# Hybrid layer: gated recurrent heads, gated convolutions, seven-product block projections

A Trainium2 kernel in Tile, and a series of changes to it. Each change is traced through the code, then its result is given.

The kernel normalises the tokens into fp16 high and low parts, `h_hi` and `h_lo`, and runs a list of windows: 32 for the heads, four for the first convolution block, 14 for pairs of convolution columns. Each window issues its units' matmuls on TensorE, and `tick` spreads the window's other steps between them. Weights are loaded into three `stage` slots by `next_w`, which `free` limits; a deferred `rest` later splits them into `whi` and `wlo` tiles, and for a pair also into one of two `e` tiles. Pair windows use `seven`, a block product with seven multiplications, while `w_out` is turned into the `Wd` tensors that `load_wo` brings back for the output projection. Tile's dependencies and its slots, given per tag in the order of first writes, order all of this.

## The inputs

The reference program's inputs, by name, type and shape:

~~~text
x: float32 [1, 2048, 1024]
c: float32 [1, 1024]
ctx: float32 [1, 256, 1024]
c_ctx: float32 [1024]
norm_w: float32 [1, 1024]
w_ada: float32 [1, 1024, 3072]
b_ada: float32 [1, 3072]
w_in: float32 [1, 1024, 9216]
hg_lb_logits: float32 [2, 2, 1024]
hg_onorm_w: float32 [1, 128]
conv_w: float32 [1, 3, 1024]
w_out: float32 [1, 2048, 1024]
final_norm_w: float32 [1024]
~~~

## The kernel

This version passes the check below. Parts that the changes do not touch are left out, as marked.

~~~python
from contextlib import ExitStack
import numpy as np
import concourse.bass as bass
import concourse.tile as tile
from concourse import mybir
from concourse._compat import with_exitstack
F32 = mybir.dt.float32
F16 = mybir.dt.float16
BF16 = mybir.dt.bfloat16
I32 = mybir.dt.int32
U8 = mybir.dt.uint8
AF = mybir.ActivationFunctionType
ALU = mybir.AluOpType
PSUM = bass.MemoryType.PSUM
DRAM = bass.MemoryType.DRAM
P = 128
D = 1024
KT = D // P
SEQ = 2048
CTX = 256
NT = SEQ + CTX
GW = 512
NG = SEQ // GW
NCH = GW // P
HEADS = 8
HG = HEADS * P
NLEV = 7
NSUB = 5
SB = 32
GRID = 64
EPS = 1e-6
Q_, V_, ZF_, ZB_, GATE_ = range(5)
EXP_UNIT = 8388608.0
def sub(t, off, dims):
    return bass.AP(t.tensor, t.offset + off, [list(t.ap[0])] + [list(d) for d in dims])
@with_exitstack
def hybrid_layer(ctx: ExitStack, tc, x, c, cx, c_ctx, norm_w, w_ada, b_ada, w_in, lbl, onorm_w, conv_w,
                 w_out, fnorm_w, masks, ident_d, sel_d, out):
    nc = tc.nc
    V, S, G, PE, SY = nc.vector, nc.scalar, nc.gpsimd, nc.tensor, nc.sync
    cp = ctx.enter_context(tc.tile_pool(name="cp", bufs=1))
    sp = ctx.enter_context(tc.tile_pool(name="sp", bufs=8))
    wp = ctx.enter_context(tc.tile_pool(name="wp", bufs=6))
    hp = ctx.enter_context(tc.tile_pool(name="hp", bufs=1))
    rp = ctx.enter_context(tc.tile_pool(name="rp", bufs=10))
    scg = tc.tile_pool(name="scp", bufs=2, side="right")
    scp = scg.__enter__()
    qpg = tc.tile_pool(name="qp", bufs=2)
    qp = qpg.__enter__()
    dp = ctx.enter_context(tc.tile_pool(name="dp", bufs=1, space=DRAM))
    pj = ctx.enter_context(tc.tile_pool(name="pj", bufs=2, space=PSUM))
    pa = ctx.enter_context(tc.tile_pool(name="pa", bufs=3, space=PSUM))
    px = ctx.enter_context(tc.tile_pool(name="px", bufs=3, space=PSUM))
    yT = [dp.tile([P, 2 * HEADS, GW], F32, name=f"yT{g}", tag=f"yT{g}") for g in range(NG)]
    def pj_t(nm):
        return pj.tile([P, 512], F32, tag="pj", name=nm)
    def pa_t(nm):
        return pa.tile([P, 512], F32, tag="pa", name=nm)
    def px_t(nm):
        return px.tile([P, 512], F32, tag="px", name=nm)
    def ring(nm):
        return rp.tile([P, GW], F32, tag="ring", name=nm)
    def q_tile(nm):
        return qp.tile([P, 2, GW], F32, tag="Q", name=nm, bufs=6)
    def f_tile(nm):
        return scp.tile([P, 2, GW], F32, tag="f", name=nm)
    def k_tile(nm):
        return scp.tile([P, 2, GW], F32, tag="K", name=nm)
    def flat(t):
        return t.rearrange("p a b -> p (a b)")
    h_hi = hp.tile([P, KT, NT], F16, name="h_hi")
    h_lo = hp.tile([P, KT, NT], F16, name="h_lo")
    junk = hp.tile([P, D], F16, name="junk")
    def rsqrt(ss, n, inv_n, nm):
        v = sp.tile([P, 16], F32, tag="rs_v", name=f"rsv_{nm}", bufs=2)[:, :n]
        y = sp.tile([P, 16], F32, tag="rs_y", name=f"rsy_{nm}", bufs=4)[:, :n]
        a = sp.tile([P, 16], F32, tag="rs_a", name=f"rsa_{nm}", bufs=2)[:, :n]
# ... lines 78 to 85 left out
    def pow2_scale(rs, nm, keep=False, room=0):
        ps = px_t(f"ss_{nm}")
        rb = sp.tile([P, 1], BF16, tag="rb", name=f"rb_{nm}", bufs=4)
        V.tensor_copy(rb, rs)
        PE.matmul(ps[:, :1], sub(rb, 0, [[0, P]]), rb, start=True, stop=True)
        if keep:
            st = cp.tile([P, 4], F32, name=f"sc_{nm}")
        else:
            st = sp.tile([P, 4], F32, tag="scale", name=f"sc_{nm}", bufs=12)
        sti = st.bitcast(I32)
        V.tensor_scalar(sti[:, 2:3], ps[:, :1].bitcast(I32), 24, None, ALU.logical_shift_right)
        V.tensor_scalar(sti[:, 0:1], sti[:, 2:3], -EXP_UNIT, (204.0 - room) * EXP_UNIT, ALU.mult, ALU.add)
        V.tensor_scalar(sti[:, 1:2], sti[:, 2:3], EXP_UNIT, (50.0 + room) * EXP_UNIT, ALU.mult, ALU.add)
        return st
    def split(st, src, hi, lo):
        S.activation(hi, src, AF.Copy, scale=st[:, 0:1])
        V.scalar_tensor_tensor(lo, src, st[:, 0:1], hi, ALU.mult, ALU.subtract)
    cc = cp.tile([P, KT, 2], F32, name="cc")
    SY.dma_start(cc[:, :, 0], c.rearrange("o (k p) -> p (o k)", p=P))
    S.dma_start(cc[:, :, 1], c_ctx.rearrange("(k p) -> p k", p=P))
    ident = cp.tile([P, P], F32, name="ident")
    nw = cp.tile([P, KT], F32, name="nw")
    bada = cp.tile([P, 2 * KT], F32, name="bada")
    ab = cp.tile([P, 2, 2, KT], F32, name="ab")
    ada = cp.tile([P, 4, 4, 2], F32, name="ada")
    sc32 = cp.tile([P, KT, 32], F32, name="sc32")
    hsc = {}
    def cond():
        sg2 = cp.tile([P, KT, 2], F32, name="sg2")
        V.memset(sc32, 0.0)
        S.activation(sg2, cc, AF.Sigmoid)
        V.tensor_tensor(sc32[:, :, 0:2], cc, sg2, ALU.mult)
# ... lines 118 to 127 left out
    def modulate_end(pada):
        ada_r = ring("ada_r")
        V.tensor_copy(ada_r, pada)
        ptr = pa_t("ada_t")
        for q in range(4):
            PE.transpose(ptr[:, q * P:(q + 1) * P], ada_r[:, q * P:(q + 1) * P], ident)
        V.tensor_tensor(ada, ptr.rearrange("p (q j m) -> p j q m", q=4, j=4)[:, :, :, 0:2],
                        sub(bada, 0, [[4, 4], [1, 4], [0, 2]]), ALU.add)
    def affine(m, room):
        adaf = ada.rearrange("p j q m -> p (j q) m")
        habs = cp.tile([P, 1], F32, name=f"habs{m}")
# ... lines 139 to 144 left out
    def norm_group(tok0, ntile, src, row0, m, nm):
        n = ntile * P
        xs = []
        ssq = sp.tile([P, 16], F32, tag="ssq", name=f"ssq_{nm}", bufs=4)
        def load(i):
            mk = q_tile if m == 0 else (f_tile, k_tile)[i]
            xt = flat(mk(f"xt_{nm}{i}"))
            (SY if i % 2 == 0 else S).dma_start(xt, src[0, row0 + i * P: row0 + (i + 1) * P, :])
            xs.append(xt)
        def square(i):
            S.activation(junk, xs[i], AF.Square, accum_out=ssq[:, i:i + 1])
        def norm():
            rstd = rsqrt(ssq[:, :ntile], ntile, 1.0 / D, nm)
            for i in range(ntile):
                V.tensor_scalar(xs[i], xs[i], rstd[:, i:i + 1], None, ALU.mult)
# ... lines 160 to 175 left out
    def load_w(col0, nm):
        w = W()
        stage = wp.tile([P, KT, P], F32, tag="stage", name=f"ws_{nm}", bufs=3)
        SY.dma_start(stage, w_in[0, :, col0:col0 + P].rearrange("(k p) n -> p k n", p=P))
        rs = sp.tile([P, 1], F32, tag="rowsum", name=f"rsum_{nm}", bufs=4)
        S.activation(junk.rearrange("p (k n) -> p k n", k=KT), stage, AF.Abs, accum_out=rs)
        def rest():
            w.st = pow2_scale(rs, nm)
            w.hi = wp.tile([P, KT, P], F16, tag="whi", name=f"wh_{nm}")
            w.lo = wp.tile([P, KT, P], F16, tag="wlo", name=f"wl_{nm}")
            split(w.st, stage, w.hi, w.lo)
        w.rest = rest
        return w
    def finish_w(w, nm):
        w.sx = sp.tile([P, 2], F32, tag="sx", name=f"sx_{nm}", bufs=10)
        for m in range(2):
            V.tensor_tensor(w.sx[:, m:m + 1], w.st[:, 1:2], hsc[m][:, 1:2], ALU.mult)
    Td = [dp.tile([P, 4, 2, KT // 2, GW], F16, name=f"Td{tp}", tag=f"Td{tp}") for tp in range(2)]
    HK = KT // 2
    def combine_steps(tp, k):
# ... lines 196 to 199 left out
        def value(nm_, kk, sl):
            r = t[nm_]
            V.tensor_tensor(r, h_hi[:, kk, sl], h_lo[:, kk, sl], ALU.add)
            return r
        def store(op, src):
            pair = rp.tile([P, 2, GW], F16, tag="ring", name=f"tp{op}_{nm}")
            S.activation(pair[:, 0], src, AF.Copy)
            V.tensor_tensor(pair[:, 1], src, pair[:, 0], ALU.subtract)
            SY.dma_start(Td[tp][:, op, :, k, :], pair)
        def buf(i):
            flush()
            return wp.tile([P, 2, GW], F32, tag="stage", name=f"tb{i}_{nm}", bufs=3)
        def one():
            b = buf(0)
            t["a"], t["b"] = b[:, 0], b[:, 1]
            a_, b_ = value("a", k, n0), value("b", k, n1)
            V.tensor_tensor(a_, b_, a_, ALU.subtract)
            store(0, a_)
        def two():
            c = buf(1)
            t["c"], t["d"] = c[:, 0], c[:, 1]
            c_ = value("c", HK + k, n1)
            V.tensor_tensor(t["b"], c_, t["b"], ALU.subtract)
            store(2, t["b"])
        def three():
            V.tensor_tensor(t["c"], t["c"], t["a"], ALU.subtract)
            store(1, t["c"])
        def four():
            d_ = value("d", HK + k, n0)
            V.tensor_tensor(d_, d_, t["c"], ALU.subtract)
            store(3, d_)
        return [one, two, three, four]
    ext = W()
    def load_pair(col0, col1, nm):
        w = W()
        stage, rs = [], []
        for i, c0 in enumerate((col0, col1)):
            sg_ = wp.tile([P, KT, P], F32, tag="stage", name=f"ws_{nm}{i}", bufs=3)
            SY.dma_start(sg_, w_in[0, :, c0:c0 + P].rearrange("(k p) n -> p k n", p=P))
            r = sp.tile([P, 1], F32, tag="rowsum", name=f"rsum_{nm}{i}", bufs=4)
            S.activation(junk.rearrange("p (k n) -> p k n", k=KT), sg_, AF.Abs, accum_out=r)
            stage.append(sg_)
            rs.append(r)
        V.tensor_tensor(rs[0], rs[0], rs[1], ALU.add)
        def rest():
            st = pow2_scale(rs[0], nm)
            ta = [wp.tile([P, KT, P], F16, tag=f"w{x_}", name=f"w{x_}a_{nm}") for x_ in ("hi", "lo")]
            tb = [wp.tile([P, KT, P], F16, tag=f"w{x_}", name=f"w{x_}b_{nm}") for x_ in ("hi", "lo")]
            ee = ext.wp2.tile([P, 2, 3 * HK, P], F16, tag="e", name=f"e_{nm}")
            te = [ee[:, 0], ee[:, 1]]
            a11, a12 = stage[0][:, :HK], stage[0][:, HK:]
            a21, a22 = stage[1][:, :HK], stage[1][:, HK:]
            s1 = rp.tile([P, HK, P], F32, tag="ring", name=f"s1_{nm}")
            split(st, stage[0], ta[0], ta[1])
            G.tensor_tensor(s1, a21, a22, ALU.add)
            split(st, a22, tb[0][:, :HK], tb[1][:, :HK])
            G.tensor_tensor(a21, a11, a21, ALU.subtract)
            split(st, s1, tb[0][:, HK:], tb[1][:, HK:])
            G.tensor_tensor(a11, s1, a11, ALU.subtract)
            split(st, a21, te[0][:, HK:2 * HK], te[1][:, HK:2 * HK])
            G.tensor_tensor(a12, a12, a11, ALU.subtract)
            split(st, a11, te[0][:, :HK], te[1][:, :HK])
            split(st, a12, te[0][:, 2 * HK:], te[1][:, 2 * HK:])
            w.ops = {}
            for i, (tile_, o) in {"A11": (ta, 0), "A12": (ta, HK), "A22": (tb, 0), "S1": (tb, HK), "S2": (te, 0),
                                  "S3": (te, HK), "S4": (te, 2 * HK)}.items():
                w.ops[i] = [x_[:, o:o + HK] for x_ in tile_]
            w.st = st
        w.rest = rest
        return w
    def small_params():
        lg = cp.tile([P, 2, 2, HEADS], F32, name="lg")
# ... lines 272 to 275 left out
        mx = cp.tile([P, 2, HEADS], F32, name="mx")
        ex = cp.tile([P, 2, 2, HEADS], F32, name="ex")
# ... lines 278 to 288 left out
    onw = cp.tile([P, 1], F32, name="onw")
    cw = cp.tile([P, 3, 8], F32, name="cw")
    lb = cp.tile([P, 2, HEADS], F32, name="lb")
    lb1 = cp.tile([P, 2, HEADS], F32, name="lb1")
    mask = qp.tile([P, NSUB, SB], U8, name="mask", bufs=1)
    def mix(t, n, B, np_, off=0):
        return sub(t, off, [[2 * B, np_], [n + B, 2], [1, B]])
    def level_k(kf, cur, n, lev):
        B = 1 << lev
        np_ = n // (2 * B)
        nb = n // B
        m = mix(kf, n, B, np_)
        V.tensor_tensor(m, m, sub(cur, nb + 1, [[2, np_], [-(nb + 1), 2], [0, B]]), ALU.mult)
    def level_q(qf, cur, n, lev):
        B = 1 << lev
        np_ = n // (2 * B)
        nb = n // B
        m = mix(qf, n, B, np_)
        V.tensor_tensor(m, m, sub(cur, 1, [[2, np_], [nb - 1, 2], [0, B]]), ALU.mult)
    def level_tot(cur, tot, tot7, n, lev, off):
        nb = n >> lev
        dst = tot7 if lev == NLEV - 1 else tot[:, off:off + nb]
        dst = sub(dst, 0, [[1, nb]])
        V.tensor_tensor(dst, sub(cur, 0, [[2, nb]]), sub(cur, 1, [[2, nb]]), ALU.mult)
        return dst, off + nb
    def new_state(nm):
        return qp.tile([P, P], F32, tag="state", name=nm, bufs=10)
    def tot7_tile(nm):
        return qp.tile([P, 2 * NCH], F32, tag="tot7", name=nm, bufs=12)
    class Seg:
        def __init__(s, hd, tok0, n, m, nm):
            s.hd, s.tok0, s.n, s.m, s.nm = hd, tok0, n, m, nm
            s.small = n < GW
            s.f = s.K = None
# ... lines 323 to 332 left out
        def value_in(s, ps, w):
            s.vT = ring(f"vT_{s.nm}")
            S.activation(s.vT[:, :s.n], ps[:, :s.n], AF.Copy, scale=w.sx[:, s.m:s.m + 1])
        def value_turn(s):
            pv = px_t(f"vt_{s.nm}")
            for ch in range(s.n // P):
                PE.transpose(pv[:, ch * P:(ch + 1) * P], s.vT[:, ch * P:(ch + 1) * P], ident)
            s.v = ring(f"v_{s.nm}")
            S.activation(s.v[:, :s.n], pv[:, :s.n], AF.Copy)
# ... lines 342 to 349 left out
        def start_levels(s):
            s.tot = ring(f"tot_{s.nm}") if s.small else scp.tile([P, 2 * GW], F32, tag="tot", name=f"tot_{s.nm}",
                                                                 bufs=1)
            s.tot7 = tot7_tile(f"tot7_{s.nm}")
            s.cur, s.off = s.f, 0
        def level_ctx(s, levs):
            for lev in levs:
                level_k(s.K, s.cur, s.n, lev)
                s.cur, s.off = level_tot(s.cur, s.tot, s.tot7, s.n, lev, s.off)
        def diag(s):
            s.start_levels()
            s.Ac = scp.tile([P, NCH, SB], F32, tag="Ac", name=f"Ac_{s.nm}")
# ... lines 362 to 369 left out
        def mixed(s, lev):
            B = 1 << lev
            n = s.n
            s.km = scp.tile([P, GW], F32, tag="km", name=f"km{lev}_{s.nm}", bufs=3)
            S.activation(sub(s.km, 0, [[2 * B, n // (2 * B)], [B, 2], [1, B]]), mix(s.K, n, B, n // (2 * B)), AF.Copy)
        def update(s, lev):
            n = s.n
            level_k(s.K, s.cur, n, lev)
            if lev + 1 < NSUB:
                s.mixed(lev + 1)
            level_q(s.qf, s.cur, n, lev)
            s.cur, s.off = level_tot(s.cur, s.tot, s.tot7, n, lev, s.off)
        def level(s, lev):
            n = s.n
            B = 1 << lev
# ... lines 385 to 428 left out
        def outer(s, i):
            pt = px_t(f"T_{s.nm}{i}")
            for ch in range(s.n // P):
                sl = slice(ch * P, (ch + 1) * P)
                PE.matmul(pt[:, sl], s.kT[i][:, sl], s.v[:, sl], start=True, stop=True)
            return pt
        def decay(s, i, ch):
            o = (1 - i) * (s.n // P) + ch
            return s.tot7[:, o:o + 1]
    class Head:
        pass
    def order(i, n):
        return list(range(n)) if i == 0 else list(range(n - 1, -1, -1))
    def context_steps(h):
# ... lines 443 to 452 left out
        def first():
            s.value_turn()
            s.start_levels()
            s.level_ctx(range(0, 3))
        return [first, lambda: s.level_ctx(range(3, NLEV)), s.key_turn, states]
    def scan_steps(h, s):
        prim = h.prim
        def states():
# ... lines 461 to 463 left out
            for ch in order(prim, NCH):
                s.Ss.append(Sp)
                Sn = new_state(f"S_{s.nm}_{ch}")
                V.scalar_tensor_tensor(Sn, Sp, s.decay(prim, ch), pp[:, ch * P:(ch + 1) * P], ALU.mult, ALU.add)
# ... lines 468 to 470 left out
            s.Ts = scp.tile([P, GW], F32, tag="Tsec", name=f"Ts_{s.nm}", bufs=5)
            S.activation(s.Ts, psec, AF.Copy)
        def outp():
# ... lines 474 to 480 left out
            S.activation(s.o, po, AF.Copy)
        return ([s.value_turn, s.diag] + [lambda lev=lev: s.level(lev) for lev in range(NSUB)]
                + [s.level5, s.level6, s.key_turn, states, outp])
    ymax = cp.tile([P, 2 * HEADS, NG], F32, name="ymax")
    def put_y(kt, g, y):
        V.tensor_reduce(ymax[:, kt, g:g + 1], y, mybir.AxisListType.X, ALU.max, apply_absolute_value=True)
        SY.dma_start(yT[g][:, kt, :], y)
    def second_steps(h, j):
        s = h.segs[-1 - j]
        sec = 1 - h.prim
        qs = (1 - sec) * GW
        def states():
            if j == 0:
                h.ssq = sp.tile([P, 16], F32, tag="ssq", name=f"ossq{h.hd}", bufs=4)
            s.Zs = []
            Sp = h.S[sec]
            for ch in order(sec, NCH):
                s.Zs.append(Sp)
                if not (j == NG - 1 and ch == order(sec, NCH)[-1]):
                    Sn = new_state(f"Z_{s.nm}_{ch}")
                    V.scalar_tensor_tensor(Sn, Sp, s.decay(sec, ch), s.Ts[:, ch * P:(ch + 1) * P], ALU.mult, ALU.add)
# ... lines 502 to 512 left out
    def head_rstd(h):
        h.rstd = rsqrt(h.ssq, 16, 1.0 / P, f"o{h.hd}")
    def gate_evac(h, j, ps, w):
        s = h.segs[-1 - j]
        s.sg = qp.tile([P, GW], F32, tag="sg", name=f"sg_{s.nm}", bufs=3)
        S.activation(s.sg, ps, AF.Sigmoid, scale=w.sx[:, 0:1])
        V.scalar_tensor_tensor(s.sg, ps, w.sx[:, 0:1], s.sg, ALU.mult, ALU.mult)
    def y_steps(h, j):
        def scale():
            s = h.segs[-1 - j]
            for ch in range(NCH):
                sl = slice(ch * P, (ch + 1) * P)
                S.activation(s.o[:, sl], s.o[:, sl], AF.Copy, scale=h.rstd[:, j * NCH + ch:j * NCH + ch + 1])
        def turn():
            s = h.segs[-1 - j]
            pt = px_t(f"oT_{s.nm}")
            for ch in range(NCH):
                sl = slice(ch * P, (ch + 1) * P)
                PE.transpose(pt[:, sl], s.o[:, sl], ident)
            y = ring(f"y_{s.nm}")
            V.scalar_tensor_tensor(y, pt, onw, s.sg, ALU.mult, ALU.mult)
            put_y(h.hd, s.tok0 // GW, y)
        return [scale, turn]
    class Conv:
        def __init__(s, b, g):
            s.b, s.g, s.nm = b, g, f"{b}_{g}"
        def c_in(s, ps, w):
            s.cg = ring(f"cg_{s.nm}")
            S.activation(s.cg, ps, AF.Copy, scale=w.sx[:, 0:1])
        def h_in(s, ps, w):
            u = ring(f"u_{s.nm}")
            V.scalar_tensor_tensor(u, ps, w.sx[:, 0:1], s.cg, ALU.mult, ALU.mult)
            s.conv(u)
        def conv(s, u):
            b = s.b
            s.cv = ring(f"cv_{s.nm}")
            S.activation(s.cv, u, AF.Copy, scale=cw[:, 1, b:b + 1])
            u3 = u.rearrange("p (r i) -> p r i", i=GRID)
# ... lines 551 to 555 left out
        def b_in(s, ps, w):
            V.scalar_tensor_tensor(s.cv, ps, w.sx[:, 0:1], s.cv, ALU.mult, ALU.mult)
        def gate(s, ps, w):
            s.sg = ring(f"csg_{s.nm}")
            S.activation(s.sg, ps, AF.Sigmoid, scale=w.sx[:, 0:1])
            V.scalar_tensor_tensor(s.sg, ps, w.sx[:, 0:1], s.sg, ALU.mult, ALU.mult)
        def finish(s):
            V.tensor_tensor(s.sg, s.sg, s.cv, ALU.mult)
            put_y(HEADS + s.b, s.g, s.sg)
        def g_in(s, ps, w):
            s.gate(ps, w)
            s.finish()
    class PairConv:
        def __init__(s, b, tp):
            s.b, s.tp = b, tp
            s.c = [Conv(b, 2 * tp), Conv(b, 2 * tp + 1)]
# ... lines 572 to 574 left out
            def through(i, raw):
                c = s.c[i]
                b = s.b
                V.scalar_tensor_tensor(raw, raw, sx, c.cg, ALU.mult, ALU.mult)
                c.conv(raw)
            def c11(ps):
                s.c[0].c_in(ps, w)
            def c21(r):
                through(0, r)
            def c22(r):
                held["h"] = r
            def c12(r):
                S.activation(r, r, AF.Copy, scale=sx)
                s.c[1].cg = r
                through(1, held["h"])
            return c11, c12, c21, c22
        def second(s, w):
            sx = w.sx[:, 0:1]
            def c11(ps):
                s.c[0].b_in(ps, w)
            def c21(r):
                s.c[0].g_in(r, w)
            def c22(r):
                s.c[1].gate(r, w)
            def c12(r):
                s.c[1].b_in(r, w)
                s.c[1].finish()
            return c11, c12, c21, c22
    def conv_right(tp):
# ... lines 604 to 606 left out
        T = ext.T[tp]
        def right(name, hl, k):
            if name == "B11":
                return hs[hl][:, k, n0]
            if name == "B21":
                return hs[hl][:, HK + k, n0]
            if name == "B22":
                return hs[hl][:, HK + k, n1]
            if name == "T1":
                return hs[hl][:, k, n1]
            return T[:, ("T2", "T3", "T4").index(name), hl, k, :]
        return right
    def seven(left, right, nk, nm, tick, c11, c12, c21, c22):
        def prod(ps, lname, name, start=True):
            hi, lo = left(lname)
            for k in range(nk):
                rh = right(name, 0, k)
                PE.matmul(ps, hi[:, k], rh, start=start and k == 0, stop=False, skip_group_check=not start)
                PE.matmul(ps, hi[:, k], right(name, 1, k), start=False, stop=False, skip_group_check=not start)
                PE.matmul(ps, lo[:, k], rh, start=False, stop=k == nk - 1, skip_group_check=not start)
                tick()
        def plus(a, b, nm_):
            r = ring(f"{nm_}_{nm}")
            V.tensor_tensor(r, a, b, ALU.add)
            return r
        a = pj_t(f"sa_{nm}")
        prod(a, "A11", "B11")
        p1 = ring(f"p1_{nm}")
        S.activation(p1, a, AF.Copy)
        b = pa_t(f"sb_{nm}")
        prod(b, "S2", "T2")
        u2 = plus(p1, b, "u2")
        prod(a, "A12", "B21", start=False)
        c11(a)
        c_ = pa_t(f"sc_{nm}")
        prod(c_, "S3", "T3")
        u3 = plus(u2, c_, "u3")
        d = pj_t(f"sd_{nm}")
        prod(d, "S1", "T1")
        c22(plus(u3, d, "c22"))
        e = pa_t(f"se_{nm}")
        prod(e, "A22", "T4")
        V.tensor_tensor(u3, u3, e, ALU.add)
        c21(u3)
        prod(d, "S4", "B22", start=False)
        V.tensor_tensor(u2, u2, d, ALU.add)
        c12(u2)
    late = W()
    late.rs = cp.tile([P, 17], F32, name="wrs")
    ext.T = {}
    pools = []
    def open_pool(nm, bufs):
        g_ = tc.tile_pool(name=nm, bufs=bufs, side="right")
        pools.append(g_)
        return g_.__enter__()
    def load_T(tp, pool):
        ext.T[tp] = pool.tile([P, 3, 2, HK, GW], F16, name=f"T{tp}", bufs=1)
        n1 = slice(tp * 2 * GW + GW, (tp + 1) * 2 * GW)
        for hl, ht in ((0, h_hi), (1, h_lo)):
            SY.dma_start(ht[:, :HK, n1], Td[tp][:, 0, hl])
        for op in (1, 2, 3):
            SY.dma_start(ext.T[tp][:, op - 1], Td[tp][:, op])
    def close_scan():
        scg.__exit__(None, None, None)
        ext.wp2 = open_pool("wp2", 2)
        load_T(0, ext.wp2)
    def close_heads():
        qpg.__exit__(None, None, None)
        ext.op = open_pool("op", 1)
        load_T(1, ext.op)
    deferred = []
    def settle(w):
        if w.rest is not None:
            rest, w.rest = w.rest, None
            rest()
    def flush():
        while deferred:
            settle(deferred.pop(0)[1])
    def wo_stage(k, nm):
        stage = wp.tile([P, D], F32, tag="stage", name=f"wos_{nm}{k}", bufs=3)
        SY.dma_start(stage, w_out[0, k * P:(k + 1) * P, :])
        return stage
    def wo_scan(k):
        S.activation(junk, wo_stage(k, "a"), AF.Abs, accum_out=late.rs[:, k:k + 1])
    def wo_scale():
        V.tensor_reduce(late.rs[:, 16:17], late.rs[:, :16], mybir.AxisListType.X, ALU.max)
        late.sc = pow2_scale(late.rs[:, 16:17], "wo", keep=True, room=1)
    OPS = ("B11", "T2", "B21", "T3", "T1", "T4", "B22")
    Wd = {o: dp.tile([P, 2, KT, GW], F16, name=f"Wd{o}", tag=f"Wd{o}") for o in OPS}
    def wo_steps(k):
        t = {}
        def store(op, src):
            pair = rp.tile([P, 2, GW], F16, tag="ring", name=f"wp{op}_{k}")
            split(late.sc, src, pair[:, 0], pair[:, 1])
            SY.dma_start(Wd[op][:, :, k, :], pair)
        def one():
            for i in range(2):
                r = ext.op.tile([P, D], F32, tag="row", name=f"wo{i}_{k}", bufs=2)
                SY.dma_start(r, w_out[0, (k + i * KT) * P:(k + i * KT + 1) * P, :])
                t[i + 1, 1], t[i + 1, 2] = r[:, :GW], r[:, GW:]
            t["t1"] = ring(f"wt1_{k}")
        def two():
            store("B11", t[1, 1])
            V.tensor_tensor(t["t1"], t[1, 2], t[1, 1], ALU.subtract)
            V.tensor_tensor(t[1, 1], t[2, 2], t["t1"], ALU.subtract)
        def three():
            store("B22", t[2, 2])
            V.tensor_tensor(t[2, 2], t[2, 2], t[1, 2], ALU.subtract)
        def four():
            store("B21", t[2, 1])
            V.tensor_tensor(t[2, 1], t[2, 1], t[1, 1], ALU.subtract)
        return [one, two, lambda: store("T1", t["t1"]), three, lambda: store("T3", t[2, 2]), four,
                lambda: store("T2", t[1, 1]), lambda: store("T4", t[2, 1])]
    def wo_at(name, hl, k):
        i = {"B11": 0, "T2": 1, "T1": 2, "T4": 3}.get(name)
        if i is not None:
            return (h_hi, h_lo)[hl][:, k, i * GW:(i + 1) * GW]
        tile_, row = {"B21": (ext.T[0], hl * KT), "B22": (ext.T[1], hl * KT), "T3": (ext.T[hl], 2 * KT)}[name]
        return sub(tile_, (row + k) * GW, [[1, GW]])
    def load_wo(name, hls=(0, 1)):
        for hl in hls:
            first_ = wo_at(name, hl, 0)
            step = wo_at(name, hl, 1).offset - first_.offset
            SY.dma_start(sub(first_, 0, [[step, KT], [1, GW]]), Wd[name][:, hl])
    def gate_steps():
        pg = []
        def part(k):
            flush()
            if k == 0:
                late.gate = ext.op.tile([P, D], F32, tag="row", name="gate_b", bufs=2)
                late.fw = ext.op.tile([P, D], F32, tag="row", name="fw", bufs=2)
                SY.dma_start(late.fw, bass.AP(fnorm_w.tensor, fnorm_w.offset, [[0, P], [1, D]]))
                pg.append(pa_t("gate_r"))
            wa = [wp.tile([P, D], F32, tag="stage", name=f"wg{k + i}", bufs=3) for i in range(2)]
            for i in range(2):
                SY.dma_start(wa[i], w_ada[0, (k + i) * P:(k + i + 1) * P, 2 * D:])
            for i in range(2):
                for j in range(2):
                    r = 64 * i + 32 * j
                    PE.matmul(pg[0][r:r + 32, :], sc32[:, k + i, :], wa[i][:, j * 512:(j + 1) * 512],
                              start=k == 0, stop=k == KT - 2)
        def end():
            sel = ring("sel")
            SY.dma_start(sel[:, :2 * P], sel_d)
            r = ring("gate_rows")
            V.tensor_copy(r, pg[0])
            for j in range(2):
                SY.dma_start(r[32 * j + 2:32 * j + 3], b_ada[:, 2 * D + j * 512: 2 * D + (j + 1) * 512])
            for j in range(2):
                pt = pa_t(f"gate{j}")
                PE.matmul(pt, sel[:, j * P:(j + 1) * P], r, start=True, stop=True)
                V.tensor_copy(late.gate[:, j * 512:(j + 1) * 512], pt)
        return [lambda k=k: part(k) for k in range(0, KT, 2)] + [end]
    windows = []
    heads = []
    def col(kind, hd):
        return kind * HG + hd * P
    for hd in range(HEADS):
        h = Head()
        h.hd, h.prim, h.segs = hd, hd % 2, []
        heads.append(h)
        h.ctx = Seg(hd, SEQ, CTX, 1, f"c{hd}")
        for i, g in enumerate(order(h.prim, NG)):
            s = Seg(hd, g * GW, GW, 0, f"{hd}_{g}")
            h.segs.append(s)
    def seg_units(h, s):
        u = [(col(ZB_, h.hd), s.tok0, s.n, lambda ps, w: s.gate_in(0, ps, w)),
             (col(ZF_, h.hd), s.tok0, s.n, lambda ps, w: s.gate_in(1, ps, w)),
             (col(V_, h.hd), s.tok0, s.n, s.value_in)]
        if not s.small:
            u.append((col(Q_, h.hd), s.tok0, s.n, s.query_in))
        return u
    def gate_unit(h, j):
        return (col(GATE_, h.hd), h.segs[-1 - j].tok0, GW, lambda ps, w: gate_evac(h, j, ps, w))
    cv0 = 5 * HG
    stretch = [("head", hd, i) for hd in range(HEADS) for i in range(NG)]
    stretch += [("conv", 0, g) for g in range(NG)]
    stretch += [("pair", b, tp) for b in range(1, 8) for tp in range(2)]
    for wi, (kind, a, i) in enumerate(stretch):
        units, chain, extra = [], [], []
        prev = None
        if kind == "head":
            h = heads[a]
# ... lines 790 to 792 left out
            if i == 1:
                chain += context_steps(h)
            prev = heads[a - 1] if a else None
        elif kind == "pair":
            pc = PairConv(a, i)
            c0 = cv0 + a * P
            units.append((("pair", c0 + 2 * 1024, c0), i, None, pc.first))
            units.append((("pair", c0 + 1024, c0 + 3 * 1024), i, None, pc.second))
        else:
            cvx = Conv(a, i)
            for j, fn in ((2, cvx.c_in), (0, cvx.h_in), (1, cvx.b_in), (3, cvx.g_in)):
                units.append((cv0 + j * 1024 + a * P, i * GW, GW, fn))
        if wi > 0 and stretch[wi - 1][0] == "head":
            _, pa_h, pi = stretch[wi - 1]
            chain += scan_steps(heads[pa_h], heads[pa_h].segs[pi])
        if prev is not None:
            if i == 1:
                units.append(gate_unit(prev, 0))
                for j in range(NG):
                    extra += second_steps(prev, j)
                extra.append(lambda prev=prev: head_rstd(prev))
            elif i == 2:
                units += [gate_unit(prev, 1), gate_unit(prev, 2)]
                extra += y_steps(prev, 0)
            elif i == 3:
                units.append(gate_unit(prev, 3))
                extra += y_steps(prev, 1) + y_steps(prev, 2)
        tail = heads[-1]
        if kind == "conv":
            if i < 3:
                units += [gate_unit(tail, j) for j in ((0,), (1, 2), (3,))[i]]
            if i == 1:
                for j in range(NG):
                    extra += second_steps(tail, j)
                extra.append(lambda: head_rstd(tail))
            elif i >= 2:
                extra += y_steps(tail, 2 * i - 4) + y_steps(tail, 2 * i - 3)
        older = None
        if kind == "head" and i == 0 and a >= 2:
            older = heads[a - 2]
        if kind == "conv" and i == 0:
            older = heads[-2]
        if older is not None:
            extra += y_steps(older, 3)
        if kind == "head" and a == 0 and i < NG - 1:
            extra += sum(norm_group((i + 1) * GW, NCH, x, (i + 1) * GW, 0, f"x{i + 1}"), []) if i else []
        if kind == "head" and a >= 2 and i % 2 == 0 and a < 6:
            extra += combine_steps((a - 2) // 2, (a % 2) * 2 + i // 2)
        if kind == "head" and a >= 6:
            n = (a - 6) * NG + i
            extra += [lambda k=k: wo_scan(k) for k in (2 * n, 2 * n + 1)]
        if kind == "pair":
            n = (a - 1) * 2 + i
            if n == 0:
                extra.append(wo_scale)
            elif n < 9:
                extra += wo_steps(n - 1)
            elif n == 10:
                extra += gate_steps()
        windows.append((units, chain, extra))
    uses = [u[0] for units, _, _ in windows for u in units]
    last = {wk: i for i, wk in enumerate(uses)}
    todo = list(dict.fromkeys(uses))
    ws = {}
    def next_w(wait=0):
        if todo:
            flush()
            wk = todo.pop(0)
            if isinstance(wk, tuple):
                ws[wk] = load_pair(wk[1], wk[2], f"p{wk[1] // P}")
            else:
                ws[wk] = load_w(wk, f"{wk // P}")
            if wait:
                deferred.append([wait, ws[wk]])
            else:
                settle(ws[wk])
    def need(wk):
        return 2 if isinstance(wk, tuple) else 1
    first = norm_group(0, NCH, x, 0, 0, "x0")
    for st in first[0]:
        st()
    cond()
    SY.dma_start(ident, ident_d)
    for st in first[1]:
        st()
    next_w()
    pada = modulate()
    SY.dma_start(bada, b_ada[0, : 2 * D].rearrange("(k p) -> p k", p=P))
    SY.dma_start(nw, norm_w.rearrange("o (k p) -> p (o k)", p=P))
    modulate_end(pada)
    affine(0, 7)
# ... lines 884 to 895 left out
    def merge_steps(a, b):
        out_, na, nb = [], len(a), len(b)
        ia = ib = 0
        while ia < na or ib < nb:
            if ib >= nb or (ia < na and ia * nb <= ib * na):
                out_.append(a[ia])
                ia += 1
            else:
                out_.append(b[ib])
                ib += 1
        return out_
    ui = 0
    free = pairs = 0
    for wi, (units, chain, extra) in enumerate(windows):
        if wi == 0:
            extra = ctx_norm[1] + ctx_norm[2] + x1_norm[1] + x1_norm[2]
        elif wi == 1:
            extra = [lambda: next_w(12)] + extra + [lambda: next_w(12)]
        steps = merge_steps(chain, extra)
        total = sum(2 * 7 * HK if u[2] is None else KT * (2 if u[2] == GW else 1) for u in units)
        pace = [0, 0]
        def tick(weight=2):
            pace[0] += weight
            for d_ in deferred:
                d_[0] -= 1
            while deferred and deferred[0][0] <= 0:
                settle(deferred.pop(0)[1])
            while pace[1] < len(steps) and pace[1] * total < pace[0] * len(steps):
                steps[pace[1]]()
                pace[1] += 1
        for wk, tok0, n, fn in units:
            w = ws[wk]
            settle(w)
            if not hasattr(w, "sx"):
                finish_w(w, f"w{ui}")
            if n is None:
                seven(w.ops.get, conv_right(tok0), HK, f"{ui}", tick, *fn(w))
            else:
                ps = pj_t(f"u{ui}")
                for k in range(KT):
                    hh = h_hi[:, k, tok0:tok0 + n]
                    PE.matmul(ps[:, :n], w.hi[:, k, :], hh, start=k == 0, stop=False)
                    PE.matmul(ps[:, :n], w.hi[:, k, :], h_lo[:, k, tok0:tok0 + n], start=False, stop=False)
                    PE.matmul(ps[:, :n], w.lo[:, k, :], hh, start=False, stop=k == KT - 1)
                    tick(2 if n == GW else 1)
                fn(ps, w)
            if last[wk] == ui:
                free += need(wk)
                pairs -= isinstance(wk, tuple)
                while todo and need(todo[0]) <= free and (not isinstance(todo[0], tuple)
                                                          or (hasattr(ext, "wp2") and pairs < 2)):
                    pairs += isinstance(todo[0], tuple)
                    free -= need(todo[0])
                    next_w(12)
            ui += 1
        while pace[1] < len(steps):
            steps[pace[1]]()
            pace[1] += 1
        if stretch[wi] == ("conv", 0, 1):
            close_scan()
        elif stretch[wi] == ("conv", 0, 3):
            close_heads()
        elif stretch[wi] == ("pair", 7, 0):
            for o in OPS[:3]:
                load_wo(o)
            load_wo("T3", (0,))
    ysc, osc = {}, {}
    def y_scale(g):
        ym = cp.tile([P, 1], F32, name=f"ym{g}")
        V.tensor_reduce(ym, ymax[:, :, g], mybir.AxisListType.X, ALU.max)
        ysc[g] = pow2_scale(ym, f"y{g}", keep=True, room=2)
        osc[g] = cp.tile([P, 1], F32, name=f"osc{g}")
        V.tensor_tensor(osc[g], ysc[g][:, 1:2], late.sc[:, 1:2], ALU.mult)
    load_wo("T3", (1,))
    for o in OPS[4:]:
        load_wo(o)
    def out_prep(t):
# ... lines 973 to 976 left out
        def load():
# ... lines 978 to 980 left out
            for i in ("11", "12", "21", "22"):
                if i == "22":
                    A[i] = ext.wp2.tile([P, KT, P], F32, tag="e", name=f"y{i}_{nm}")
                else:
                    A[i] = wp.tile([P, KT, P], F32, tag="stage", name=f"y{i}_{nm}", bufs=3)
            for i in ("11", "21", "22", "12"):
                c0, r0 = (int(i[1]) - 1) * KT, o0 + (int(i[0]) - 1) * P
                SY.dma_start(A[i], yT[g][:, c0:c0 + KT, r0:r0 + P])
        def put(name, src):
            hi = wp.tile([P, KT, P], F16, tag="whi", name=f"h{name}_{nm}")
            lo = wp.tile([P, KT, P], F16, tag="wlo", name=f"l{name}_{nm}")
            split(ysc[g], src, hi, lo)
            ops[name] = (hi, lo)
        def sums():
            s1 = A["s1"] = ext.wp2.tile([P, KT, P], F32, tag="e", name=f"s1_{nm}")
            V.tensor_tensor(s1, A["21"], A["22"], ALU.add)
            V.tensor_tensor(A["21"], A["11"], A["21"], ALU.subtract)
            V.tensor_tensor(A["11"], s1, A["11"], ALU.subtract)
            put("S2", A["11"])
        def s4():
            V.tensor_tensor(A["12"], A["12"], A["11"], ALU.subtract)
            put("S4", A["12"])
        return [load, lambda: put("A11", A["11"]), sums, lambda: put("A12", A["12"]), lambda: put("S3", A["21"]),
                lambda: put("S1", A["s1"]), lambda: put("A22", A["22"]), s4]
    def out_pair(t, tick):
        g = t // 2
# ... lines 1007 to 1009 left out
        for m in range(2):
            r0 = (2 * t + m) * P
            xt.append([ring(f"x{m}{j}_{nm}") for j in range(2)])
            for j in range(2):
                SY.dma_start(xt[m][j], x[0, r0:r0 + P, j * 512:(j + 1) * 512])
            ssq.append(sp.tile([P, 16], F32, tag="ssq", name=f"fssq{m}_{nm}", bufs=4))
        def add(m, j, src, r):
            js = slice(j * 512, (j + 1) * 512)
            V.scalar_tensor_tensor(r, src, osc[g], late.gate[:, js], ALU.mult, ALU.mult)
            V.tensor_tensor(xt[m][j], xt[m][j], r, ALU.add)
            S.activation(junk[:, :512], xt[m][j], AF.Square, accum_out=ssq[m][:, j:j + 1])
        def end(m):
            V.tensor_tensor(ssq[m][:, 2:3], ssq[m][:, 0:1], ssq[m][:, 1:2], ALU.add)
            rstd = rsqrt(ssq[m][:, 2:3], 1, 1.0 / D, f"f{m}_{nm}")
            for j in range(2):
                js = slice(j * 512, (j + 1) * 512)
                V.scalar_tensor_tensor(xt[m][j], xt[m][j], rstd, late.fw[:, js], ALU.mult, ALU.mult)
                r0 = (2 * t + m) * P
                (SY if j else S).dma_start(out[0, r0:r0 + P, js], xt[m][j])
        def c12(r):
            add(0, 1, r, r)
            end(0)
        def c21(r):
            add(1, 0, r, r)
            end(1)
        seven(ops.get, wo_at, KT, nm, tick, lambda ps: add(0, 0, ps, ring(f"r_{nm}")), c12, c21,
              lambda r: add(1, 1, r, r))
    NP_ = SEQ // P // 2
    opsd = {}
# ... lines 1039 to 1041 left out
    def put_next():
        if done[0] < len(steps):
            for f_ in steps[done[0]]:
                f_()
            done[0] += 1
    def out_tick():
        done[1] += 1
        if done[1] % KT == 0:
            put_next()
# ... lines 1051 to 1054 left out
    for g_ in reversed(pools):
        g_.__exit__(None, None, None)
_INS = ['x', 'c', 'ctx', 'c_ctx', 'norm_w', 'w_ada', 'b_ada', 'w_in', 'hg_lb_logits', 'hg_onorm_w',
        'conv_w', 'w_out', 'final_norm_w']
def _constants():
    p = np.arange(P)
    diff = (p[:, None] % SB) ^ np.arange(SB)[None, :]
    m = np.zeros((P, NSUB, SB), np.float32)
    for lev in range(NSUB):
# ... lines 1064 to 1069 left out
def kernel(**inputs):
# ... lines 1071 to 1075 left out
    args = [nc.dram_tensor(n, a.shape, mybir.dt.from_np(a.dtype), kind="ExternalInput").ap()
            for n, a in arrays.items()]
    args.append(nc.dram_tensor("out_0", (1, SEQ, D), F32, kind="ExternalOutput").ap())
# ... lines 1079 to 1083 left out
~~~

## The check

Each version is built for the chip and then run in the instruction-level simulator with its race detector on. The run must end, and the outputs must be finite and agree with the reference within bounds. A version can fail by a data race (a PSUM bank conflict among them), a semaphore race, a deadlock, NaN or inf, wrong values, a read of memory that it has not written, or a refusal by the build. The simulator fills memory that was never written with NaN and refuses most reads of bytes that still belong to an earlier tile. Tile gives a tile its slot at its first write; tiles of one tag take their slots in the order in which the code first writes them, while other ready work may be reordered; a deadlock over slots is found when the kernel is built.

## Change 1, to the kernel above

~~~diff
--- before.py
+++ after.py
@@ -693,30 +693,26 @@
         late.sc = pow2_scale(late.rs[:, 16:17], "wo", keep=True, room=1)
     OPS = ("B11", "T2", "B21", "T3", "T1", "T4", "B22")
     Wd = {o: dp.tile([P, 2, KT, GW], F16, name=f"Wd{o}", tag=f"Wd{o}") for o in OPS}
-    def wo_steps(k):
-        t = {}
+    def wo_step(k):
         def store(op, src):
             pair = rp.tile([P, 2, GW], F16, tag="ring", name=f"wp{op}_{k}")
             split(late.sc, src, pair[:, 0], pair[:, 1])
             SY.dma_start(Wd[op][:, :, k, :], pair)
-        def one():
-            for i in range(2):
-                r = ext.op.tile([P, D], F32, tag="row", name=f"wo{i}_{k}", bufs=2)
-                SY.dma_start(r, w_out[0, (k + i * KT) * P:(k + i * KT + 1) * P, :])
-                t[i + 1, 1], t[i + 1, 2] = r[:, :GW], r[:, GW:]
-            t["t1"] = ring(f"wt1_{k}")
-        def two():
-            store("B11", t[1, 1])
-            V.tensor_tensor(t["t1"], t[1, 2], t[1, 1], ALU.subtract)
-            V.tensor_tensor(t[1, 1], t[2, 2], t["t1"], ALU.subtract)
-        def three():
-            store("B22", t[2, 2])
-            V.tensor_tensor(t[2, 2], t[2, 2], t[1, 2], ALU.subtract)
-        def four():
-            store("B21", t[2, 1])
-            V.tensor_tensor(t[2, 1], t[2, 1], t[1, 1], ALU.subtract)
-        return [one, two, lambda: store("T1", t["t1"]), three, lambda: store("T3", t[2, 2]), four,
-                lambda: store("T2", t[1, 1]), lambda: store("T4", t[2, 1])]
+        flush()
+        a, b = wo_stage(k, "b"), wo_stage(k + KT, "b")
+        b11, b12, b21, b22 = a[:, :GW], a[:, GW:], b[:, :GW], b[:, GW:]
+        t1 = ring(f"wt1_{k}")
+        V.tensor_tensor(t1, b12, b11, ALU.subtract)
+        store("B11", b11)
+        store("T1", t1)
+        V.tensor_tensor(b11, b22, t1, ALU.subtract)
+        store("B22", b22)
+        V.tensor_tensor(b22, b22, b12, ALU.subtract)
+        store("T2", b11)
+        store("T3", b22)
+        store("B21", b21)
+        V.tensor_tensor(b21, b21, b11, ALU.subtract)
+        store("T4", b21)
     def wo_at(name, hl, k):
         i = {"B11": 0, "T2": 1, "T1": 2, "T4": 3}.get(name)
         if i is not None:
@@ -846,7 +842,7 @@
             if n == 0:
                 extra.append(wo_scale)
             elif n < 9:
-                extra += wo_steps(n - 1)
+                extra.append(lambda k=n - 1: wo_step(k))
             elif n == 10:
                 extra += gate_steps()
         windows.append((units, chain, extra))
~~~

The change merges the eight staged `wo_steps` into one `wo_step`, which calls `flush()` and then loads its two `w_out` rows into `stage` tiles instead of `row` tiles. Two things are to be checked: whether the three `stage` slots serve both these rows and the `load_pair` loads around them, and whether each half of `a` and `b` is overwritten only after its last use as an operand.

`wo_step` is its window's only step, so it runs at the first tick. In windows with i = 0 the pair loaded at the end of the window before is still deferred; `flush()` emits its `rest` ahead of `a` and `b`. With `pairs < 2`, that pair was loaded only after another pair's last product, so its `e` slot comes from code already issued, and its two `stage` tiles drain without needing anything from `wo_step`. In windows with i = 1 nothing is pending at the first tick, and the next `load_pair` follows every use of `a` and `b`. Two rows therefore fit in three slots, and the loads behind them wait only for earlier code.

`t1` reads `b12` and `b11`. `b11` is stored before it becomes `b22` minus `t1`. `b22` is stored before it becomes `b22` minus `b12`, which is the last read of `b12`. T2 and T3 are then stored. `b21` is stored before T2 is subtracted from it, and T4 is stored last. Each half is replaced after its last use as an operand.

Verdict: it passes the check.

Result: the version passed the check.

## Change 2, on top of change 1

~~~diff
--- before.py
+++ after.py
@@ -672,8 +672,11 @@
         load_T(0, ext.wp2)
     def close_heads():
         qpg.__exit__(None, None, None)
-        ext.op = open_pool("op", 1)
-        load_T(1, ext.op)
+        op = open_pool("op", 1)
+        load_T(1, op)
+        late.gate = op.tile([P, D], F32, name="gate_b")
+        late.fw = op.tile([P, D], F32, name="fw")
+        SY.dma_start(late.fw, bass.AP(fnorm_w.tensor, fnorm_w.offset, [[0, P], [1, D]]))
     deferred = []
     def settle(w):
         if w.rest is not None:
@@ -729,9 +732,6 @@
         def part(k):
             flush()
             if k == 0:
-                late.gate = ext.op.tile([P, D], F32, tag="row", name="gate_b", bufs=2)
-                late.fw = ext.op.tile([P, D], F32, tag="row", name="fw", bufs=2)
-                SY.dma_start(late.fw, bass.AP(fnorm_w.tensor, fnorm_w.offset, [[0, P], [1, D]]))
                 pg.append(pa_t("gate_r"))
             wa = [wp.tile([P, D], F32, tag="stage", name=f"wg{k + i}", bufs=3) for i in range(2)]
             for i in range(2):
~~~

The change allocates `late.gate` and `late.fw` in `close_heads`, as tiles of their own in the pool `op`, loads `late.fw` there, and drops `ext.op`. Two things are to be checked: whether no code that still runs reads `ext.op`, and whether `gate_b` and `fw` fit beside `T1` in the pool with separate slots that stay valid until `out_pair` has read them.

In the version it starts from, the printed code uses `ext.op` in `close_heads` and in the two `row` tiles of `part(0)`; `wo_step` takes its rows from `wo_stage`. The diff removes both `row` calls and hands a local `op` to `load_T`, which records its tile in `ext.T[1]`. `wo_at` reaches the pool through `ext.T` alone, so the dropped attribute has no printed reader left.

`T1` is 3·2·4·512 fp16 values per partition, 24 KiB. Two `row` slots of 4 KiB made 32 KiB; `gate_b` and `fw`, 4 KiB each under their own names, make the same 32 KiB. No other tile carries those names, so neither slot is handed on. `late.fw` is written by the DMA in `close_heads`, after `("conv", 0, 3)`. `late.gate` is first written by the `V.tensor_copy` in `end` of `gate_steps`, in window `("pair", 6, 0)`. `add` and `end` in `out_pair` read them later, and the pool closes only in `for g_ in reversed(pools)`.

Verdict: it passes the check.

Result: the version passed the check.

## Change 3, to the kernel above

~~~diff
--- before.py
+++ after.py
@@ -941,10 +941,7 @@
                 fn(ps, w)
             if last[wk] == ui:
                 free += need(wk)
-                pairs -= isinstance(wk, tuple)
-                while todo and need(todo[0]) <= free and (not isinstance(todo[0], tuple)
-                                                          or (hasattr(ext, "wp2") and pairs < 2)):
-                    pairs += isinstance(todo[0], tuple)
+                while todo and need(todo[0]) <= free and (not isinstance(todo[0], tuple) or hasattr(ext, "wp2")):
                     free -= need(todo[0])
                     next_w(12)
             ui += 1
~~~

The change removes the `pairs < 2` condition, so a weight pair is loaded whenever `free` covers it and `wp2` is open. Two things are to be checked: whether a third pair's `e` tile can get one of the two slots without blocking the work that must free one, and whether `gate_steps` can get its `stage` tiles while that pair holds two of three.

Four weights serve window 0 and window 1 adds two `next_w(12)`; the conv stretch uses five of these six, so `free` stands at 1. The GATE column's end, then c and h, then b and g each bring it to 2, so a third pair, the first for a = 2, is loaded before `("pair", 1, 0)`. Its `rest` fills the last two of six `whi` slots, finishes with `s1`, and stops at `split(st, a21, ...)` because both `e` slots are taken. It keeps two `stage` tiles and no `ring` tile. The slot comes from the first a = 1 pair, last read in `("pair", 1, 1)`, where `wo_steps` takes only `row` and `ring` tiles. Later pairs finish in the order in which `e` is requested.

`gate_steps` runs in `("pair", 6, 0)`, while the first a = 7 pair waits for `("pair", 6, 1)`. One `stage` slot remains for eight tiles. Of the two `wa` tiles, the matmuls for `i` read `wa[i]` alone, so `wa[0]` is released after two matmuls and `wa[1]` follows in its slot. No gate step needs `e`, so `pg[0]` completes.

Verdict: it passes the check.

Result: the version passed the check.

## Change 4, to the kernel above

~~~diff
--- before.py
+++ after.py
@@ -854,9 +854,13 @@
     last = {wk: i for i, wk in enumerate(uses)}
     todo = list(dict.fromkeys(uses))
     ws = {}
+    deferred = []
+    def settle(w):
+        if w.rest is not None:
+            rest, w.rest = w.rest, None
+            rest()
     def next_w(wait=0):
         if todo:
-            flush()
             wk = todo.pop(0)
             if isinstance(wk, tuple):
                 ws[wk] = load_pair(wk[1], wk[2], f"p{wk[1] // P}")
~~~

The change defines `deferred` and `settle` again just before `next_w`, and removes the `flush()` call with which `next_w` began. Two things are to be checked: whether `flush`, `tick` and `next_w` all work on the same `deferred` list, and whether the three `stage` slots can serve a new load while an earlier load's `rest` is still pending.

`deferred` and `settle` are local names of `hybrid_layer`. `flush`, `tick` and `next_w` look them up when called, so all three see the list bound last. Only `next_w` appends, and it is defined after the second binding, so the list left behind is empty. The second `settle` has the same body as the first.

A single load takes one `stage` tile, and its `rest` follows 12 ticks later; an ordinary unit has `KT` = 8 ticks. Where a head's columns end, one load follows each unit, at ticks 8, 16, 24. The first settles at tick 20, so at most two are pending, on two of three slots. `buf` and `part` still call `flush()` before taking `stage`, and a `wo_scan` tile is released by its own Abs pass. Pair loads take two slots, but lie at least two units of 8 ticks or one `seven` of 28 apart, both more than 12, so the earlier `rest` is already issued. No pending `rest` reads a later load's tile, so every slot is released.

Verdict: it passes the check.

Result: the version passed the check.

## Change 5, on top of change 2

~~~diff
--- before.py
+++ after.py
@@ -937,10 +937,7 @@
                 fn(ps, w)
             if last[wk] == ui:
                 free += need(wk)
-                pairs -= isinstance(wk, tuple)
-                while todo and need(todo[0]) <= free and (not isinstance(todo[0], tuple)
-                                                          or (hasattr(ext, "wp2") and pairs < 2)):
-                    pairs += isinstance(todo[0], tuple)
+                while todo and need(todo[0]) <= free and (not isinstance(todo[0], tuple) or hasattr(ext, "wp2")):
                     free -= need(todo[0])
                     next_w(12)
             ui += 1
~~~

The change removes the `pairs < 2` condition in the version where `wo_step` takes its rows from `stage`, so `free` and `wp2` alone govern pair loads. Two things are to be checked: whether a third pair's `e` tile can get a slot before later work depends on it, and whether `wo_step` can get two `stage` tiles without holding up `ring` tiles that the running `seven` needs.

Four weights serve window 0 and window 1 adds two `next_w(12)`; the conv stretch uses five of these six, so `free` is 1. The GATE column's end brings it to 2 and loads the first a = 1 pair; c and h load the second; b and g now load the first a = 2 pair. Its `rest` comes in `("pair", 1, 0)`. Both `e` slots belong to the a = 1 pairs, so `split(st, a21, ...)` waits and its two `stage` tiles stay held.

In `("pair", 1, 1)` the first tick calls `wo_step(0)`. `a` takes the third `stage` slot and `b` gets none, so `store("B22", b22)` cannot write its `ring` tile. `p1` of the running `seven` is later in that tag's order. Without `p1` there is no `u2` or `u3`, `d` is not read, and `prod(d, "S4", "B22", start=False)` cannot start; the `pj` and `pa` slots fill. That product must read the first a = 1 pair's `e` before its slot is released. So `e` waits for S4, S4 for `p1`, `p1` for `b`, `b` for `stage`, and `stage` for `e`: a deadlock.

Verdict: it deadlocks.

Result: the version deadlocked.

~~~text
DeadlockException: Deadlock detected!
Tile e_p58_16371 (needed by I-16382, InstActivation from kernel.py::101) is waiting for a slot of tag 'e' of pool 'wp2' (bufs=2); all of that tag's slots are held by e_p49_16247, e_p57_16138.
Tile wos_b8_16581 (needed by I-16582, InstDMACopy from kernel.py::690) is waiting for a slot of tag 'stage' of pool 'wp' (bufs=3); all of that tag's slots are held by wos_b0_16579, ws_p580_16283, ws_p581_16287.
Tile sa_203_16733 (needed by I-16734, InstMatmult from kernel.py::624) is waiting for a slot of tag 'pj' of pool 'pj' (bufs=2); all of that tag's slots are held by sa_202_16575, sd_202_16671.
Tile sb_203_16748 (needed by I-16749, InstMatmult from kernel.py::624) is waiting for a slot of tag 'pa' of pool 'pa' (bufs=3); all of that tag's slots are held by sb_202_16627, sc_202_16656, se_202_16686.
[cut]
~~~

## Change 6, to the kernel above

~~~diff
--- before.py
+++ after.py
@@ -700,23 +700,27 @@
             split(late.sc, src, pair[:, 0], pair[:, 1])
             SY.dma_start(Wd[op][:, :, k, :], pair)
         def one():
-            for i in range(2):
-                r = ext.op.tile([P, D], F32, tag="row", name=f"wo{i}_{k}", bufs=2)
-                SY.dma_start(r, w_out[0, (k + i * KT) * P:(k + i * KT + 1) * P, :])
-                t[i + 1, 1], t[i + 1, 2] = r[:, :GW], r[:, GW:]
-            t["t1"] = ring(f"wt1_{k}")
+            t["a"], t["b"] = wo_stage(k, "b"), wo_stage(k + KT, "b")
+            b11, b12 = t["a"][:, :GW], t["a"][:, GW:]
+            t1 = t["t1"] = ring(f"wt1_{k}")
+            V.tensor_tensor(t1, b12, b11, ALU.subtract)
+            store("B11", b11)
+            store("T1", t1)
         def two():
-            store("B11", t[1, 1])
-            V.tensor_tensor(t["t1"], t[1, 2], t[1, 1], ALU.subtract)
-            V.tensor_tensor(t[1, 1], t[2, 2], t["t1"], ALU.subtract)
+            b11, b22 = t["a"][:, :GW], t["b"][:, GW:]
+            V.tensor_tensor(b11, b22, t["t1"], ALU.subtract)
+            store("T2", b11)
+            store("B22", b22)
         def three():
-            store("B22", t[2, 2])
-            V.tensor_tensor(t[2, 2], t[2, 2], t[1, 2], ALU.subtract)
+            b12, b22 = t["a"][:, GW:], t["b"][:, GW:]
+            V.tensor_tensor(b12, b22, b12, ALU.subtract)
+            store("T3", b12)
         def four():
-            store("B21", t[2, 1])
-            V.tensor_tensor(t[2, 1], t[2, 1], t[1, 1], ALU.subtract)
-        return [one, two, lambda: store("T1", t["t1"]), three, lambda: store("T3", t[2, 2]), four,
-                lambda: store("T2", t[1, 1]), lambda: store("T4", t[2, 1])]
+            t2, b21 = t["a"][:, :GW], t["b"][:, :GW]
+            store("B21", b21)
+            V.tensor_tensor(b21, b21, t2, ALU.subtract)
+            store("T4", b21)
+        return [one, two, three, four]
     def wo_at(name, hl, k):
         i = {"B11": 0, "T2": 1, "T1": 2, "T4": 3}.get(name)
         if i is not None:
~~~

The change regroups `wo_steps` into four steps that keep their two `w_out` rows in `stage` tiles instead of `row` tiles, and it forms T3 in place of `b12`. Two things are to be checked: whether every half-row holds the intended operand when it is stored or subtracted, and whether three `stage` slots serve these rows across the steps alongside a `load_pair` whose `rest` is deferred.

`one` forms `t1` as `b12` minus `b11` and stores B11 and T1. `two` replaces `b11` by `b22` minus `t1`, which is T2, and stores it and the untouched `b22`. `three` replaces `b12` by `b22` minus `b12`, which is T3. `four` stores `b21` and then subtracts T2. Every half holds its intended operand.

A pair window has 28 ticks per `seven` and `total` 112, so four steps run at ticks 1, 15, 29 and 43. In `("pair", 1, 1)`, `one` takes two of three `stage` slots. After tick 28 a pair ends and `next_w(12)` calls `load_pair`: its first tile takes the third slot and its second must wait for a row. Its `rest` is issued at tick 40, so `s1` stands before the `ring` tiles of `four`. `G.tensor_tensor(s1, a21, a22, ALU.add)` needs the second tile. Both rows are last used in `four`, where `store("B21", b21)` must write its `ring` tile after `s1`. So the second tile waits for the rows, the rows for `four`, `four` for `s1`, and `s1` for the second tile: a deadlock.

Verdict: it deadlocks.

Result: the version deadlocked.

~~~text
DeadlockException: Deadlock detected!
Tile ws_p581_16672 (needed by I-16673, InstDMACopy from kernel.py::238) is waiting for a slot of tag 'stage' of pool 'wp' (bufs=3); all of that tag's slots are held by wos_b0_16537, wos_b8_16539, ws_p580_16668.
If the tiles on a line above must be live at the same time, raise bufs= for their tag or give some of them another tag.
  line 1083, in kernel: with tile.TileContext(nc) as tc:
~~~
